# A change to a kernel

A Trainium2 kernel in Tile. Each change is traced through the code before it is run; then its result is given, and at the end why.

## The inputs

From the reference program:

~~~python
D_MODEL = 1024
BATCH = 1
SEQ = 512
DEPTH = 1
GRID_W = 64
HEAD_DIM = 64
N_Q_HEADS = 8
N_KV_HEADS = 2
Q_PER_KV = N_Q_HEADS // N_KV_HEADS
ATTN_WIDTH = N_Q_HEADS * HEAD_DIM
KV_WIDTH = N_KV_HEADS * HEAD_DIM
Q_BLOCK = 128
ROPE_THETA = 10000.0
AXIAL_DIM = HEAD_DIM // 2
SSD_D_INNER = D_MODEL
SSD_HEADDIM = 64
SSD_HEADS = SSD_D_INNER // SSD_HEADDIM
SSD_GROUPS = 2
SSD_HEADS_PER_GROUP = SSD_HEADS // SSD_GROUPS
SSD_STATE = 128
CONV_K = 5
CHUNK = 128
CONV_CH = SSD_D_INNER + 2 * SSD_GROUPS * SSD_STATE
N_BRANCH = 2
D_FF = ((8 * D_MODEL // 3 + 255) // 256) * 256
EPS = 1e-6
IN_SPLITS = (ATTN_WIDTH, KV_WIDTH, KV_WIDTH, SSD_D_INNER, CONV_CH, 2 * SSD_HEADS, N_BRANCH * D_MODEL)
D_IN_PROJ = sum(IN_SPLITS)
kernel_name = "hybrid_gqa_ssd_gated_sandwich_block"
_drawn_inputs = setup_inputs
def setup_inputs(seed: int = 0) -> dict:
    key = jax.random.key(seed)
    ks = jax.random.split(key, 24)
    L = DEPTH
    nrm = lambda k, shape, fan_in: jax.random.normal(k, shape, jnp.float32) * fan_in ** -0.5
    gain = lambda k, shape: 1.0 + 0.05 * jax.random.normal(k, shape, jnp.float32)
    dt0 = jnp.exp(jax.random.uniform(ks[6], (2, L, SSD_HEADS), jnp.float32, math.log(1e-3), math.log(1e-1)))
    dt_bias = dt0 + jnp.log(-jnp.expm1(-dt0))
    a_log = jnp.log(jax.random.uniform(ks[7], (2, L, SSD_HEADS), jnp.float32, 1.0, 16.0))
    return {
        "x": jax.random.normal(ks[0], (BATCH, SEQ, D_MODEL), jnp.float32),
        "w_in": nrm(ks[1], (L, D_MODEL, D_IN_PROJ), D_MODEL),
        "q_norm": gain(ks[2], (L, HEAD_DIM)),
        "k_norm": gain(ks[3], (L, HEAD_DIM)),
        "conv_w": nrm(ks[4], (L, CONV_K, CONV_CH), CONV_K),
        "conv_b": 0.02 * jax.random.normal(ks[5], (L, CONV_CH), jnp.float32),
        "dt_bias_f": dt_bias[0],
        "dt_bias_b": dt_bias[1],
        "a_log_f": a_log[0],
        "a_log_b": a_log[1],
        "d_skip": 1.0 + 0.1 * jax.random.normal(ks[8], (L, SSD_HEADS), jnp.float32),
        "ssd_norm": gain(ks[9], (L, SSD_D_INNER)),
        "w_attn_proj": nrm(ks[10], (L, ATTN_WIDTH, D_MODEL), ATTN_WIDTH),
        "w_ssd_proj": nrm(ks[11], (L, SSD_D_INNER, D_MODEL), SSD_D_INNER),
        "w_out": nrm(ks[12], (L, D_MODEL, D_MODEL), D_MODEL),
        "norm1_pre": gain(ks[13], (L, D_MODEL)),
        "norm1_post": gain(ks[14], (L, D_MODEL)),
        "norm2_pre": gain(ks[15], (L, D_MODEL)),
        "norm2_post": gain(ks[16], (L, D_MODEL)),
        "w_gate_up": nrm(ks[17], (L, D_MODEL, 2 * D_FF), D_MODEL),
        "w_down": nrm(ks[18], (L, D_FF, D_MODEL), D_FF),
    }
def setup_inputs(seed=0):
    import zlib
    import numpy as np
    out = dict(_drawn_inputs(seed))
    spreads = {}
    factors = {'q_norm': 8.0, 'k_norm': 8.0, 'conv_b': 2.845}
    for name, (base, spread) in spreads.items():
        noise = np.random.default_rng([zlib.crc32(name.encode()), seed]).standard_normal(out[name].shape)
        drawn = base * np.exp(spread * noise) if base else spread * noise
        out[name] = __import__('jax').numpy.asarray(drawn.astype(out[name].dtype))
    for name, factor in factors.items():
        out[name] = (out[name] * factor).astype(out[name].dtype)
    return out
~~~

## The kernel

This version passes the check below. Parts that the changes do not touch are left out, as marked.

~~~python
import numpy as np
from contextlib import ExitStack
from itertools import chain
import concourse.bass as bass
import concourse.tile as tile
from concourse import mybir
F32 = mybir.dt.float32
F32R = mybir.dt.float32r
BF16 = mybir.dt.bfloat16
I32 = mybir.dt.int32
U32 = mybir.dt.uint32
AF = mybir.ActivationFunctionType
ALU = mybir.AluOpType
AX = mybir.AxisListType
PSUM = bass.MemoryType.PSUM
DRAM = bass.MemoryType.DRAM
P = 128
D = 1024
S = 512
NT = S // P
KD = D // P
HD = 64
NQ = 8
NKV = 2
DFF = 2816
NF = DFF // P
EPS = 1e-6
NG = 2
XBH = 4
KVH = (0, 1, 3)
RBK = (5, 2)
RK = 5
XAT = (0, 0, 2, 4, 6, 8, 8, 8, 8)
EARLY = 2
PIN = 9
WARM = 9
AHEAD = 2
C_TRIF, C_TRIB, C_ID, C_DEL, C_END = 0, 128, 256, 384, 392
R_DTB, R_AL, R_D, R_QK, R_END = 0, 32, 64, 80, 336
BLOCKS = ("A11", "A12", "A22", "R1", "R2", "R3", "R4")
class Halves:
    def __init__(self, tiles):
        self.tiles = tiles
    def __getitem__(self, at):
        p, c = at
        i = c.start // 512
        return self.tiles[i][p, c.start - 512 * i : c.stop - 512 * i]
class Block:
    def __init__(self, ctx, tc, a, out):
        self.tc, self.nc, self.a, self.out = tc, tc.nc, a, out
        self.V, self.A, self.G, self.T = tc.nc.vector, tc.nc.scalar, tc.nc.gpsimd, tc.nc.tensor
        pool = lambda name, bufs, **kw: ctx.enter_context(tc.tile_pool(name=name, bufs=bufs, **kw))
        self.cp = pool("cp", 1)
        self.tp = pool("tp", 6)
        self.wp = pool("wp", 3)
        self.mp = pool("mp", 1)
        self.early = ExitStack()
        self.bp = self.early.enter_context(tc.tile_pool(name="bp", bufs=4))
        self.sp = self.early.enter_context(tc.tile_pool(name="sp", bufs=1))
        self.pp = pool("pp", 2, space=PSUM)
        self.dp = pool("dp", 1, space=DRAM)
        self.n = 0
        self.wseq, self.wraw, self.wready = self.weights(), [], []
    def nm(self, s):
        self.n += 1
        return f"{s}_{self.n}"
    SLOTS = {"x": 14, "z": 8, "q": 15, "t": 17, "e": 25}
    def slot(self, tag, shape, dt=F32, name="s"):
        pool = self.mp if tag == "t" else self.sp
        return pool.tile([P] + list(shape), dt, tag=tag, name=self.nm(name), bufs=self.SLOTS[tag])
    def const(self, shape, dt=F32, name="c"):
        n = self.nm(name)
        return self.cp.tile(list(shape), dt, tag=n, name=n)
    def tiny(self, n, name="t", dt=F32):
        return self.tp.tile([P, 16], dt, tag=name, name=self.nm(name))[:, :n]
    def ps(self, tag):
        return self.pp.tile([P, 512], F32, tag=tag, name=self.nm(tag))
    def load(self, dst, src):
        self.nc.sync.dma_start(dst, src)
    def weights(self):
        a = self.a
        for k0, kn in ((0, 3), (3, 3), (6, 2)):
            yield a["w_kv"][:, k0 : k0 + kn, :], kn * 288, "v" if k0 == 0 else "g"
        for j in range(12):
            yield a["w_xbc"][j], 1024, "g"
        for n in range(2):
            for i in range(4):
                yield a["w_z"][n, i], 1024, "g"
        for j in range(2 * KD):
            yield a["w_g"][j], 1024, "g"
        for j in range(KD):
# ... lines 92 to 96 left out
    def wload(self):
        c = next(self.wseq, None)
        if c is not None:
            src, n, lo = c
            raw = self.wp.tile([P, 1024], F32, tag="raw", name=self.nm("raw"))
            self.load(raw[:, :n], src)
            self.wraw.append((raw, n, lo))
    def wnext(self):
        while len(self.wready) <= AHEAD and self.presplit():
            pass
        return self.wready.pop(0)
    def presplit(self):
        if not self.wraw:
            self.wload()
        if not self.wraw:
            return False
        raw, n, lo = self.wraw.pop(0)
        e = self.V if lo == "v" else self.G
        h, l = (self.wp.tile([P, 1024], F32R, tag=s, name=self.nm(s), bufs=4) for s in ("whi", "wlo"))
        self.A.copy(h[:, :n], raw[:, :n])
        e.tensor_tensor(l[:, :n], raw[:, :n], h[:, :n].bitcast(F32), ALU.subtract)
        self.wready.append((h, l))
        return True
    def square_sum(self, dst, src, scale=1.0):
        j = self.tp.tile([P, 512], BF16, tag="junk", name=self.nm("junk"), bufs=1)
        self.A.activation(j, src, AF.Square, scale=scale, accum_out=dst)
    def row_rstd(self, ss, dst, sqrt=False):
        V = self.V
        s2 = ss.rearrange("p (t i) -> p t i", i=2)
        v = self.tiny(NT, "rv")
        V.tensor_tensor(v, s2[:, :, 0], s2[:, :, 1], ALU.add)
        V.tensor_scalar(v, v, 1.0 / D, EPS, ALU.mult, ALU.add)
        V.tensor_copy(dst, self.rsqrt(v, NT, sqrt))
        diag = self.slot("t", [NT, P], name="diag")
        for t in range(NT):
            V.tensor_scalar(diag[:, t], self.ident, dst[:, t : t + 1], None, ALU.mult)
        return diag.rearrange("p t s -> p (t s)")
    def spread(self, diag, bank, tag):
        p = self.ps(bank)
        self.T.matmul(p, self.ones, diag, start=True, stop=True)
        row = self.slot(tag, [S], name="row")
        self.A.copy(row, p)
        return row
    def mm3(self, o, lh, ll, rh, rl, first, last):
        self.T.matmul(o, ll, rh, start=first, stop=False)
        self.T.matmul(o, lh, rl, start=False, stop=False)
        self.T.matmul(o, lh, rh, start=False, stop=last)
    def hilo(self, hi, lo, src):
        self.last_hi = self.A.copy(hi, src)
        self.V.tensor_tensor(lo, src, hi.bitcast(F32), ALU.subtract)
    def rsqrt(self, v, n, sqrt=False):
        V = self.V
        nv, y, t = (self.tiny(n, s) for s in ("rn", "ry", "rt"))
        V.tensor_scalar(nv, v, -0.5, None, ALU.mult)
        if sqrt:
            self.last_sqrt = self.A.activation(t, v, AF.Sqrt)
            V.reciprocal(y, t)
        return self.newton(v, nv, y, t, 1 if sqrt else 3)
    def newton(self, v, nv, y, t, steps):
        V = self.V
        if steps > 1:
            yi = y.bitcast(I32)
            V.tensor_scalar(yi, v.bitcast(I32), 1, None, ALU.arith_shift_right)
            V.tensor_scalar(yi, yi, -1, 0x5F3759DF, ALU.mult, ALU.add)
        for _ in range(steps):
            if v.shape[-1] == 1:
                V.tensor_scalar(t, y, y, nv, ALU.mult, ALU.mult)
            else:
                V.tensor_tensor(t, y, y, ALU.mult)
                V.tensor_tensor(t, t, nv, ALU.mult)
            V.scalar_tensor_tensor(y, t, 1.5, y, ALU.add, ALU.mult)
        return y
    def rms_cols(self, halves, sqrt=False, scale=1.0):
        V, A = self.V, self.A
        ss = self.tiny(2, "ss")
        for i, h in enumerate(halves):
            self.square_sum(ss[:, i : i + 1], h, scale)
            if i == 0:
                V.tensor_scalar(ss[:, 0:1], ss[:, 0:1], 1.0 / D, EPS, ALU.mult, ALU.add)
        v = self.tiny(1, "rv")
        V.tensor_scalar(v, ss[:, 1:2], 1.0 / D, ss[:, 0:1], ALU.mult, ALU.add)
        return self.rsqrt(v, 1, sqrt)
    def gain(self, name, tag):
        g = []
        for i in range(2):
            t = self.slot(tag, [512], name="gn")
            self.load(t, self.a[name][i * 512 : i * 512 + 512].partition_broadcast(P))
            g.append(t)
        return g
    def setup(self):
        V, A, G, T, a = self.V, self.A, self.G, self.T, self.a
# ... lines 188 to 190 left out
        raws = [self.wp.tile([P, 1024], F32, tag="raw", name=self.nm("raw")) for _ in range(3)]
        raws.append(Halves([self.slot("q", [512], name="raw") for _ in range(2)]))
        wh, wl = ([self.wp.tile([P, 1024], F32R, tag=n, name=self.nm(n), bufs=4) for _ in range(4)] for n in ("whi", "wlo"))
        gcol = self.const([P, KD], name="gcol")
        self.cst = cst = self.const([P, C_END], name="cst")
        self.ident = cst[:, C_ID : C_ID + P]
        half = lambda w, k: w[k // 2][:, k % 2 * 512 : k % 2 * 512 + 512]
        for k in range(KD):
            xT.append(self.slot("t", [S], name="xT"))
            self.load(xT[k], a["xT"][k * P : k * P + P])
            if k == 0:
                self.load(gcol, a["norm1_pre"])
            self.load(half(raws, k), a["w_q"][k // 2, :, k % 2 * 512 : k % 2 * 512 + 512])
            if k == 4:
                self.load(self.ident, a["cst"][:, C_ID : C_ID + P])
            for t, i in xs[XAT[k] : XAT[k + 1]]:
                self.load(x[t][i], a["x"][t * P : t * P + P, i * 512 : i * 512 + 512])
        for _ in range(3):
            self.wload()
        self.ones = self.const([P, P], name="ones")
        self.rstd = self.const([P, NT], name="rstd")
        ss = self.tiny(2 * NT, "ss")
        engines = {getattr(mybir.EngineType, n) for n in ("PE", "Activation", "DVE", "Pool")}
        with self.tc.manual_schedule(engines=engines):
            V.memset(self.ones, 1.0)
            A.activation(self.tiny(1, "rt"), self.ones[:, 0:1], AF.Sqrt)
            warm = self.ps("sa")
            for _ in range(WARM):
                T.matmul(warm[:, :P], self.ones, self.ones, start=True, stop=True)
            pq = [self.ps(("sc", "mm")[t % 2]) for t in range(NT)]
            for k in range(KD):
                xh.append(self.slot("q", [S], F32R, "xh"))
                xl.append(self.slot("x", [S], F32R, "xl"))
                A.mul(xh[k], xT[k], gcol[:, k : k + 1])
# ... lines 225 to 231 left out
            rb = self.ps("sa")
# ... lines 233 to 238 left out
        self.hT = [[self.bp.tile([P, 4, S], F32R, tag="b8", name=self.nm("hT")) for _ in range(2)] for _ in range(2)]
        q = [self.slot("t", [512], name="q") for _ in range(NT)]
        rbs = self.slot("t", [S], name="rbs")
        first = A.copy(rbs, rb)
# ... lines 243 to 269 left out
        return q
    def hk(self, T2, k, sl=slice(0, S)):
        return T2[0][k // 4][:, k % 4, sl], T2[1][k // 4][:, k % 4, sl]
    def rope_tables(self):
        V = self.V
# ... lines 275 to 280 left out
        for j, sc in ((0, HD ** -0.5), (1, 1.0)):
# ... lines 282 to 284 left out
        self.kT = [[self.slot("q", [S], F32R, "kT") for _ in range(2)] for _ in range(NKV)]
    def head_squares(self, src, i):
        sq = self.slot("t", [512], name="sq")
        self.A.activation(sq, src, AF.Square)
        self.V.tensor_reduce(self.hr[0][:, 8 * i : 8 * i + 8], self.hv(sq), AX.X, ALU.add)
    def head_rstd(self):
        ss, nv, y, t = self.hr
        self.V.tensor_scalar(ss, ss, 1.0 / HD, EPS, ALU.mult, ALU.add)
        self.V.tensor_scalar(nv, ss, -0.5, None, ALU.mult)
        self.newton(ss, nv, y, t, 3)
        self.hr = y
    def head_rope(self, src, cos, sin, nh, r):
        V = self.V
        n = nh * HD
        h3 = lambda z: z.rearrange("p (h d) -> p h d", h=nh)
        v5 = lambda z: z.rearrange("p (h e b d) -> p h e b d", h=nh, e=2, b=2)
        b1, b2 = self.slot("t", [n], name="b1"), self.slot("t", [n], name="b2")
        V.tensor_tensor(h3(b1), h3(src), cos, ALU.mult)
        for b in range(2):
            self.G.tensor_tensor(v5(b2)[:, :, :, b], v5(src)[:, :, :, 1 - b], sin(b), ALU.mult)
        V.tensor_tensor(b1, b1, b2, ALU.add)
        V.tensor_tensor(h3(b1), h3(b1), r.unsqueeze(2).to_broadcast([P, nh, HD]), ALU.mult)
        return h3(b1)
    def trr(self, dst, src):
        self.T.transpose(dst.bitcast(F32R), src, self.identr)
    def qrope(self, qs):
        V, A = self.V, self.A
# ... lines 312 to 322 left out
    def q_transposed(self, sts):
        V, A = self.V, self.A
        for h in range(NQ):
            p = self.ps("sb")
            for t in range(NT):
                self.trr(p[:, t * P : t * P + P], sts[t][h // 4][:, h % 4].rearrange("p e d -> p (e d)"))
            qT = self.slot("q", [S], F32R, "qT")
            (A.copy if h % 2 else V.tensor_copy)(qT, p)
            self.qT.append(qT)
    def kvproj(self):
        V, A, T, a = self.V, self.A, self.T, self.a
# ... lines 334 to 342 left out
        pks = [self.ps(tag) for tag in ("sb", "sb", "sa", "sa")]
# ... lines 344 to 354 left out
    def krope(self, kk):
        V, A = self.V, self.A
# ... lines 357 to 363 left out
        for half in range(2):
# ... lines 365 to 370 left out
    def k_transposed(self, sts):
        V, A = self.V, self.A
        for half in range(2):
            for e in range(2):
                p = self.ps("sb")
                for i in range(4):
                    self.trr(p[:, i * P : i * P + P], sts[half][e][:, i].rearrange("p e d -> p (e d)"))
                p4 = p.rearrange("p (t g s) -> p t g s", t=2, g=2)
                for g in range(NKV):
                    dst = self.kT[g][e][:, half * 256 : half * 256 + 256].rearrange("p (t s) -> p t s", t=2)
                    (A.copy if g else V.tensor_copy)(dst, p4[:, :, g])
    def decays(self):
        V, A, T = self.V, self.A, self.T
        new = lambda name: self.const([P, NT, 32], name=name)
        packs = []
        def tmp(name):
            i = len(packs) % 4
            if i == 0:
                packs.append(self.slot("t", [4, NT, 32], name="dk"))
            else:
                packs.append(packs[-1])
            return packs[-1][:, i]
# ... lines 393 to 396 left out
        A.activation(u, ax, AF.Exp, scale=-1.0)
# ... lines 398 to 414 left out
        p = self.ps("sc")
        af, ab = (z.rearrange("p (c h) -> p c h", c=NT) for z in (tmp("ab").rearrange("p c h -> p (c h)")[:, i : i + 64] for i in (0, 64)))
# ... lines 417 to 439 left out
        for st, src, j, o in ((stl, v, 2, 0), (str_, fg, 0, 2)):
# ... lines 441 to 447 left out
            p = self.ps("sc")
# ... lines 449 to 451 left out
    def xbc(self):
        V, A, T, a = self.V, self.A, self.T, self.a
# ... lines 454 to 457 left out
        for j in range(12):
            wh, wl = self.wnext()
            p = self.ps(("mm", "sc")[j // 2 % 2])
# ... lines 461 to 478 left out
            else:
                self.CT.append(u)
    def x_transposed(self, half, us):
        for c in range(NT):
            p = self.ps("sa")
            for i, u in enumerate(us):
                self.T.transpose(p[:, i * P : i * P + P], u[:, c * P : c * P + P], self.ident)
            (self.A.copy if c % 2 else self.V.tensor_copy)(self.xs[c][half], p)
    def b_transposed(self, u):
        p = self.ps("sa")
        for c in range(NT):
            self.T.transpose(p[:, c * P : c * P + P], u[:, c * P : c * P + P], self.ident)
        b = self.slot("x", [NT, P], name="Bt")
        self.A.copy(b, p.rearrange("p (c n) -> p c n", c=NT))
        self.Bt.append(b)
    def chan_major(self, p, wh, wl, hT, sl=slice(0, S), ks=range(KD), first=True, last=True):
        ks = list(ks)
        for k in ks:
            hh, hl = self.hk(hT, k, sl)
            c = slice(k * P, k * P + P)
            self.mm3(p[:, sl], wh[:, c], wl[:, c], hh, hl, first and k == ks[0], last and k == ks[-1])
# ... lines 500 to 504 left out
                p = self.ps("mm")
# ... lines 506 to 514 left out
    def softmax_rows(self, h):
        V, A, T = self.V, self.A, self.T
# ... lines 517 to 519 left out
            ps = self.ps("sa")
# ... lines 521 to 533 left out
    def transpose_probs(self, prs):
        pt = []
        for k in range(NT):
            pp = self.ps("sb")
            for t in range(NT):
                self.T.transpose(pp[:, t * P : t * P + P], prs[t][:, k * P : k * P + P], self.ident)
            d = self.slot("t", [S], name="pt")
            (self.A.copy if k % 2 else self.V.tensor_copy)(d, pp)
            pt.append(d)
        return pt
# ... lines 544 to 553 left out
                po = self.ps("sc")
# ... lines 555 to 563 left out
    def attn_proj(self):
        self.at = []
        for j in range(KD):
            wh, wl = self.wnext()
            p = self.ps("mm")
            for k in range(4):
                c = slice(k * P, k * P + P)
                self.mm3(p, wh[:, c], wl[:, c], *self.aT[k], k == 0, k == 3)
            at = self.slot("t", [S], name="at")
            self.A.copy(at, p)
            self.at.append(at)
    def spill(self, p):
        st = self.tp.tile([P, S], F32, tag="spill", name=self.nm("spill"), bufs=2)
        self.A.copy(st, p)
        n = self.nm("spd")
        d = self.dp.tile([P, S], F32, tag=n, name=n)
        self.load(d, st)
        return d
    def gates(self, js):
        for j in js:
            wh, wl = self.wnext()
            p = self.ps("mm")
            self.chan_major(p, wh, wl, self.hT)
            self.g_d[j] = self.spill(p)
            yield 5.2
    @staticmethod
    def hv(t):
        return t.rearrange("p (h d) -> p h d", h=8)
    def bch(self, t, c, d, g):
        return t[:, c, d * 16 + g * 8 : d * 16 + g * 8 + 8].unsqueeze(2).to_broadcast([P, 8, HD])
    def step(self, H, c, d, g):
        xw = self.slot("t", [512], name="xw")
        self.V.tensor_tensor(self.hv(xw), self.hv(self.xs[c][g]), self.bch(self.wst, c, d, g), ALU.mult)
        p = self.ps("sb")
        self.T.matmul(p, self.Bt[g][:, c], xw, start=True, stop=True)
        n = self.slot("t", [512], name="H")
        if H is None:
            self.A.copy(n, p)
        else:
            self.G.tensor_tensor(self.hv(n), self.hv(H), self.bch(self.dec, c, d, g), ALU.mult)
            self.V.tensor_tensor(n, n, p, ALU.add)
        return n
    def ssd_pre(self, c, g):
        V, A, T = self.V, self.A, self.T
        cc = slice(c * P, c * P + P)
        pcb = self.ps("sb")
        T.matmul(pcb[:, :P], self.BT[g][:, cc], self.CT[g][:, cc], start=True, stop=True)
        cb = self.slot("t", [2, P], name="cb")
        A.copy(cb[:, 0], pcb[:, :P])
        V.tensor_tensor(cb[:, 1], cb[:, 0], self.ident, ALU.mult)
        cd = self.tiny(1, "cd")
        V.tensor_reduce(cd, cb[:, 1], AX.X, ALU.add)
# ... lines 616 to 619 left out
    def ssd_decay(self, c, g, b, cb):
        V, A, T = self.V, self.A, self.T
# ... lines 622 to 626 left out
        r = self.R[c, b]
        pf, pb = self.ps("sa"), self.ps("sa")
        for p, d in ((pf, 0), (pb, 1)):
            rr = slice(d * 64 + g * 32, d * 64 + g * 32 + 32)
            T.matmul(p, self.lT[rr, c], r[rr], start=True, stop=True)
        E = self.slot("t", [4, P], name="E")
        pf4 = pf.rearrange("p (h l) -> p h l", h=4)
# ... lines 634 to 637 left out
    def ssd_combine(self, c, g, yd, dcol, H):
        V, G, T = self.V, self.G, self.T
        y = self.slot("q", [512], name="y")
        G.tensor_tensor(self.hv(y), self.hv(self.xs[c][g]), dcol.unsqueeze(2).to_broadcast([P, 8, HD]), ALU.mult)
        for d in range(2):
            if H[d] is None:
                continue
            po = self.ps("sb")
            T.matmul(po, self.CT[g][:, c * P : c * P + P], H[d], start=True, stop=True)
            t1 = self.slot("q", [512], name="t1")
            V.tensor_tensor(self.hv(t1), self.hv(po), self.bch(self.ecs, c, d, g), ALU.mult)
# ... lines 649 to 652 left out
    def ssd(self):
        V, T = self.V, self.T
        self.R = {}
        self.zss = self.const([P, 2 * NT], name="zss")
        hb = [[None, None] for _ in range(NT)]
        for c in range(NT - 1, 0, -1):
            for g in range(2):
                hb[c - 1][g] = self.step(hb[c][g], c, 1, g)
                yield 0.9
        hf = [None, None]
        units = [(c, g, b) for c in range(NT) for g in range(2) for b in range(2)]
        pre, E = {}, {}
        def ahead(i):
            if i < len(units):
                c, g, b = units[i]
                if b == 0:
                    pre[c, g] = self.ssd_pre(c, g)
                E[i] = self.ssd_decay(c, g, b, pre[c, g][0])
        ahead(0)
        for i, (c, g, b) in enumerate(units):
            ahead(i + 1)
            if b == 0:
                yd = self.ps("sc")
            for j in range(4):
                h = 4 * b + j
                T.matmul(yd[:, h * HD : h * HD + HD], E[i][:, j], self.xs[c][g][:, h * HD : h * HD + HD], start=True, stop=True)
            yield 1.6
            if b == 1:
# ... lines 681 to 688 left out
    def ssd_transposed(self):
        self.yT = [[self.bp.tile([P, 4, S], F32R, tag="b8", name=self.nm("yT")) for _ in range(2)] for _ in range(2)]
        for k in range(KD):
            p = self.ps(("sa", "sb")[k // 2 % 2])
            for c in range(NT):
                self.T.transpose(p[:, c * P : c * P + P], self.z[c][k // 4][:, (k % 4) * P : (k % 4) * P + P], self.ident)
            hi, lo = self.hk(self.yT, k)
            g = self.gssd[:, k : k + 1]
            self.A.mul(hi, p, g)
            self.V.scalar_tensor_tensor(lo, p, g, hi.bitcast(F32), ALU.mult, ALU.subtract)
    def y_rstd(self):
        diag = self.row_rstd(self.zss, self.rstd)
        self.ry = self.spread(diag, "sb", "t")
    def mix(self):
        V, A, G = self.V, self.A, self.G
        self.mT = []
        for j in range(KD):
            wh, wl = self.wnext()
            p = self.ps(("mm", "sc")[j % 2])
            self.chan_major(p, wh, wl, self.yT)
            ga, gs = (self.slot("q", [S], name=n) for n in ("ga", "gs"))
            at = self.at[j]
            for dst, src in ((ga, self.g_d[j]), (gs, self.g_d[KD + j])):
                self.load(dst, src)
            A.activation(ga, ga, AF.Sigmoid)
            A.activation(gs, gs, AF.Sigmoid)
# ... lines 715 to 717 left out
            V.tensor_tensor(gs, gs, at, ALU.add)
            hi, lo = self.slot("t", [S], F32R, "mTh"), self.slot("t", [S], F32R, "mTl")
            self.hilo(hi, lo, gs)
            self.mT.append((hi, lo))
    def banks8(self):
        return [[self.ps(tag) for _ in range(2)] for tag in ("sa", "sb", "mm", "sc")]
    def token_major8(self, nk, ntail, lhs, epilogue):
        po = self.banks8()
        w = []
        def one(k, t, n):
            hh, hl = lhs(k)
            wh, wl = w[k]
            tok, c = slice(t * P, t * P + P), slice(n * 512, n * 512 + 512)
            self.mm3(po[t][n], hh[:, tok], hl[:, tok], wh[:, c], wl[:, c], k == 0, k == nk - 1)
        for k in range(nk):
            w.append(self.wnext())
            if k < nk - ntail:
                for t in range(NT):
                    for n in range(2):
                        one(k, t, n)
        rest = None
        for t in range(NT):
            for n in range(2):
                for k in range(nk - ntail, nk):
                    one(k, t, n)
            if rest:
                rest()
            rest = epilogue(t, po[t])
        return rest
    def out_proj(self):
        V, A, G, T = self.V, self.A, self.G, self.T
        self.blk = {n: [self.sp.tile([P, 4, 256], F32R, tag="A", name=self.nm(n), bufs=14) for _ in range(2)] for n in BLOCKS}
        g1, g2 = self.gain("norm1_post", "e"), self.gain("norm2_pre", "e")
        self.x2_d = []
        self.xss = self.const([P, 2 * NT], name="xss")
        plain = {}
        def part(name, t, src, lo):
            hi, l = (b[:, :, t % 2 * P : t % 2 * P + P] for b in self.blk[name])
            s4 = src.rearrange("p (k s) -> p k s", k=4)
            A.copy(hi, s4)
            lo.tensor_tensor(l, s4, hi.bitcast(F32), ALU.subtract)
        def blocks(m, t):
            p = []
            for i in range(2):
                p.append(self.ps(("sa", "sb", "mm", "sc")[t]))
                for k in range(4):
                    T.transpose(p[i][:, k * P : k * P + P], m[i][:, k * P : k * P + P], self.ident)
            if t < 2:
                for i in range(2):
                    part(("A11", "A12")[i], t, p[i], V)
                    f = self.slot("e", [512], name="af")
                    A.copy(f, p[i])
                    plain[t, i] = f
                return
            a11, a12 = plain[t - 2, 0], plain[t - 2, 1]
            r = {n: self.slot("e", [512], name=n) for n in ("R1", "R2", "R3", "R4")}
            V.tensor_tensor(r["R3"], a11, p[0], ALU.subtract)
            part("R3", t, r["R3"], G)
            V.tensor_copy(r["R2"], p[0])
            V.tensor_tensor(r["R1"], p[1], r["R2"], ALU.subtract)
            V.scalar_tensor_tensor(r["R2"], r["R1"], -1.0, a11, ALU.mult, ALU.subtract)
            V.scalar_tensor_tensor(r["R4"], r["R2"], -1.0, a12, ALU.mult, ALU.subtract)
            part("R4", t, r["R4"], V)
            part("R2", t, r["R2"], G)
            part("A22", t, p[1], V)
            part("R1", t, r["R1"], G)
        def epilogue(t, po):
            x = [self.slot("e", [512], name="xr") for _ in range(2)]
            for i in range(2):
                self.load(x[i], self.a["x"][t * P : t * P + P, i * 512 : i * 512 + 512])
            m = [self.slot("e", [512], name="m") for _ in range(2)]
            r = self.rms_cols(po, sqrt=True)
            for i in range(2):
                V.tensor_tensor(m[i], po[i], g1[i], ALU.mult)
            for i in range(2):
                V.scalar_tensor_tensor(x[i], m[i], r, x[i], ALU.mult, ALU.add)
            n = self.nm("x2d")
            d = self.dp.tile([P, D], F32, tag=n, name=n)
            for i in range(2):
                self.load(d[:, i * 512 : i * 512 + 512], x[i])
            self.x2_d.append(d)
            for i in range(2):
                V.tensor_tensor(m[i], x[i], g2[i], ALU.mult)
            for i in range(2):
                self.square_sum(self.xss[:, 2 * t + i : 2 * t + i + 1], x[i])
            return lambda: blocks(m, t) if t != 2 else late.append((m, t))
        late = []
        rest = self.token_major8(KD, 4, lambda k: self.mT[k], epilogue)
        return (lambda: blocks(*late[0])), rest
    def product(self, dst, w, a, start):
        ah, al = self.blk[a]
        for k in range(4):
            c = slice(k * P, k * P + P)
            for i, (x, y) in enumerate(((w[1][:, c], ah), (w[0][:, c], al), (w[0][:, c], ah))):
                self.T.matmul(dst, x, y[:, k], start=start and k == 0 and i == 0, stop=k == 3 and i == 2, skip_group_check=True)
    def ffn(self, blocks2, blocks3):
        V, A, G = self.V, self.A, self.G
        self.act = []
        def prepare(j):
            raw = [self.wp.tile([P, 1024], F32, tag="raw", name=self.nm("raw")) for _ in range(2)]
            for i in range(2):
                self.load(raw[i], self.a["w_gu"][j, i])
            b11, b12, b22, b21 = raw[0][:, :512], raw[0][:, 512:], raw[1][:, :512], raw[1][:, 512:]
            w = {}
            def split(src, dst, lo):
                A.copy(dst[0], src)
                lo.tensor_tensor(dst[1], src, dst[0].bitcast(F32), ALU.subtract)
            w["B11"] = [self.slot("e", [512], F32R, "b11") for _ in range(2)]
            wide = [[self.wp.tile([P, 1024], F32R, tag=s, name=self.nm(s), bufs=4) for s in ("whi", "wlo")] for _ in range(3)]
            for n, (i, c) in {"B22": (0, 0), "B21": (0, 1), "P1": (1, 0), "P3": (1, 1), "P2": (2, 0), "P4": (2, 1)}.items():
                w[n] = [t[:, c * 512 : c * 512 + 512] for t in wide[i]]
            p = {n: self.slot("e", [512], name=n) for n in ("P1", "P2", "P3", "P4")}
            G.tensor_tensor(p["P3"], b12, b22, ALU.add)
            G.tensor_tensor(p["P1"], b11, b12, ALU.add)
            split(raw[1], wide[0], V)
            split(b11, w["B11"], V)
            V.tensor_tensor(p["P2"], p["P1"], b22, ALU.add)
            V.tensor_tensor(p["P4"], p["P2"], b21, ALU.add)
            for n in ("P3", "P2", "P4", "P1"):
                split(p[n], w[n], V)
            return w
        rb = None
        ready, late = [], None
        def finish(j, w, u, x7, pw, g):
            self.product(u[:, :256], w["P1"], "R1", False)
            up = self.slot("e", [512], name="up")
            A.copy(up[:, :256], pw[:, :256])
            V.tensor_tensor(up[:, :256], up[:, :256], u[:, :256], ALU.add)
            V.tensor_tensor(up[:, 256:], x7, u[:, :256], ALU.add)
            V.tensor_tensor(g, g, rb, ALU.mult)
            A.activation(g, g, AF.Silu)
            act = self.slot("t" if j < self.SLOTS["t"] else "e", [S], name="act")
            V.scalar_tensor_tensor(act, up, -1.0, g, ALU.mult, ALU.mult)
            self.act.append(act)
        first = []
        for j in range(2):
            w = prepare(j)
            v, u = self.ps("sb"), self.ps("sa")
            self.product(v[:, :256], w["B21"], "A12", True)
            if j == 0:
                blocks2()
            self.product(u[:, :256], w["B11"], "A11", True)
            first.append((w, v, u))
        blocks3()
        rb = self.spread(self.row_rstd(self.xss, self.rstd, sqrt=True), "mm", "e")
        for j in range(NF):
            if j < 2:
                w, v, u = first[j]
            else:
                w = prepare(j)
                v, u = self.ps("sb"), self.ps("sa")
                self.product(v[:, :256], w["B21"], "A12", True)
                self.product(u[:, :256], w["B11"], "A11", True)
            if late:
                finish(*late)
            g = self.slot("e", [512], name="g")
            A.copy(g[:, :256], v[:, :256])
            V.tensor_tensor(g[:, :256], g[:, :256], u[:, :256], ALU.add)
            px, pw = self.ps("sc"), self.ps("mm")
            self.product(px[:, :256], w["P3"], "R3", True)
            x7 = self.slot("e", [256], name="x7")
            A.copy(x7, px[:, :256])
            self.product(pw[:, :256], w["B22"], "R4", True)
            self.product(u[:, :256], w["P2"], "R2", False)
            self.product(px[:, :256], w["P4"], "A22", False)
            A.copy(g[:, 256:], px[:, :256])
            V.tensor_tensor(g[:, 256:], g[:, 256:], u[:, :256], ALU.add)
            late = (j, w, u, x7, pw, g)
        finish(*late)
    def down(self):
        V, A = self.V, self.A
        g = self.gain("norm2_post", "e")
        self.wseq = ((self.a["w_dn"][j], 1024, "v") for j in range(NF))
        split = {}
        def lhs(k):
            for i in range(k // 2 * 2, min(k // 2 * 2 + 4, NF), 2):
                if i not in split:
                    split[i] = hi, lo = [self.sp.tile([P, 2, S], F32R, tag="A", name=self.nm(n), bufs=14) for n in ("ach", "acl")]
                    for e in range(2):
                        A.copy(hi[:, e], self.act[i + e])
                        V.tensor_tensor(lo[:, e], self.act[i + e], hi[:, e].bitcast(F32), ALU.subtract)
            return [h[:, k % 2] for h in split[k // 2 * 2]]
        def epilogue(t, po):
            x = [self.slot("e", [512], name="x2") for _ in range(2)]
            for i in range(2):
                self.load(x[i], self.x2_d[t][:, i * 512 : i * 512 + 512])
            m = [self.slot("e", [512], name="o") for _ in range(2)]
            r2 = self.rstd[:, t : t + 1]
            r = self.rms_cols(po, sqrt=True, scale=r2)
            V.tensor_tensor(r, r, r2, ALU.mult)
            for i in range(2):
                V.tensor_tensor(m[i], po[i], g[i], ALU.mult)
            for i in range(2):
                V.scalar_tensor_tensor(m[i], m[i], r, x[i], ALU.mult, ALU.add)
                self.load(self.out[t * P : t * P + P, i * 512 : i * 512 + 512], m[i])
        self.token_major8(NF, 4, lhs, epilogue)
    @staticmethod
    def weave(main, main_us, fill, fill_us):
        done = at = 0.0
        for us in main:
            at += us
            while done / fill_us < at / main_us:
                n = next(fill, None)
                if n is None:
                    break
                done += n
        for _ in fill:
            pass
    def run(self):
# ... lines 927 to 929 left out
        self.xbc()
        with self.tc.issue_after(self.tap[PIN].ins):
            ks = self.krope(kk)
            qs = self.qrope(qs)
        self.g_d = [None] * (2 * KD)
        fill = chain(self.zproj(), self.gates(range(NG)))
        self.k_transposed(ks)
        for _ in range(EARLY):
# ... lines 938 to 940 left out
        self.weave(self.attention(), 46.0, fill, 5.2 * (8 + NG - EARLY))
        with self.tc.issue_after(self.last_exp.ins):
            for z in self.z:
                for i in range(2):
                    self.A.activation(z[i], z[i], AF.Silu)
        self.weave(self.ssd(), 41.0, self.gates(range(NG, 2 * KD)), 5.2 * (2 * KD - NG))
        self.ssd_transposed()
# ... lines 948 to 951 left out
        with self.tc.tile_pool(name="lp", bufs=1, reuse_waits="tile") as self.sp:
            self.feed_forward()
    def feed_forward(self):
        with self.tc.manual_schedule(engines={mybir.EngineType.PE}):
            self.ffn(*self.out_proj())
        self.down()
def shape_constants():
    i = np.arange(P)
    c = np.zeros((P, C_END), np.float32)
    c[:, C_TRIF : C_TRIF + P] = i[:, None] <= i[None, :]
    c[:, C_TRIB : C_TRIB + P] = i[:, None] >= i[None, :]
    c[:, C_ID : C_ID + P] = i[:, None] == i[None, :]
    c[:, C_DEL : C_DEL + 8] = ((i[:, None] % 64) // 4) % 8 == np.arange(8)[None, :]
    return c
def rope_tables():
    f = np.float32
    half = HD // 2
    inv = f(10000.0) ** (-np.arange(0, half, 2, dtype=f) / f(half))
    tok = np.arange(S)
    ang = [(tok // 64).astype(f)[:, None] * inv[None], (tok % 64).astype(f)[:, None] * inv[None]]
    cos = np.concatenate([np.cos(ang[0])] * 2 + [np.cos(ang[1])] * 2, 1)
    sin = np.concatenate([-np.sin(ang[0]), np.sin(ang[0]), -np.sin(ang[1]), np.sin(ang[1])], 1)
    lay = lambda tab: tab.reshape(NT, P, HD).transpose(1, 0, 2)
    return np.stack([lay(cos), lay(sin)], 1).astype(f)
def lay_out(inputs):
    g = {n: np.asarray(v)[0] for n, v in inputs.items()}
    w = g["w_in"]
    q, kv, z, xbc, dt, gt = (w[:, s] for s in (slice(0, 512), slice(512, 768), slice(768, 1792), slice(1792, 3328),
                                               slice(3328, 3360), slice(3360, 5408)))
    def rows(m, n, kk):
        K, N = m.shape
        return m.reshape(K // (P * kk), kk, P, N // n, n).transpose(3, 0, 2, 1, 4).reshape(N // n, K // (P * kk), P, kk * n)
    def pairs(m):
        gt, up = m[:NF], m[NF:]
        first, second = np.concatenate([gt[..., :512], up[..., :512]], 2), np.concatenate([up[..., 512:], gt[..., 512:]], 2)
        return np.stack([first, second], 1)
    swap = np.arange(HD).reshape(2, 2, 16)[:, ::-1].reshape(HD)
    r = [g["dt_bias_f"], g["dt_bias_b"], g["a_log_f"], g["a_log_b"], g["d_skip"],
         g["q_norm"], g["q_norm"][swap], g["k_norm"], g["k_norm"][swap]]
    conv = np.concatenate([g["conv_w"], g["conv_b"][None]], 0)
    o = {
        "x": g["x"],
# ... lines 994 to 1005 left out
        "w_gu": pairs(rows(g["w_gate_up"], P, KD)[:, 0]),
        "w_dn": g["w_down"].reshape(NF, P, D),
    }
    o["xT"] = g["x"].T
    for n in ("norm1_pre", "ssd_norm"):
        o[n] = g[n].reshape(KD, P).T
    for n in ("norm1_post", "norm2_pre", "norm2_post"):
        o[n] = g[n]
    return {n: np.ascontiguousarray(v) for n, v in o.items()}
def kernel(**inputs):
    import concourse.bacc as bacc
# ... lines 1017 to 1019 left out
    for n, v in lay_out(inputs).items():
        arrays[f"in_{n}"] = v
        a[n] = nc.dram_tensor(f"in_{n}", v.shape, mybir.dt.from_np(v.dtype), kind="ExternalInput").ap()
    out = nc.dram_tensor("out_0", (S, D), F32, kind="ExternalOutput").ap()
    with tile.TileContext(nc) as tc, ExitStack() as ctx:
        Block(ctx, tc, a, out).run()
    r = run_bass_kernel_spmd(nc, [arrays], core_ids=[0])
    return r.results[0]["out_0"].reshape(1, S, D)
~~~

## The check

Each version is built for the chip and then run in the instruction-level simulator with its race detector on. The run must end, and the outputs must be finite and agree with the reference within bounds. A version can fail by a data race, a semaphore race, a deadlock, NaN or inf, wrong values, a read of memory that it has not written, or a refusal by the build. The simulator fills memory that was never written with NaN and refuses most reads of bytes that still belong to an earlier tile. Tile gives a tile its slot at its first write; tiles of one tag take their slots in the order in which the code first writes them, while other ready work may be reordered; a deadlock over slots is found when the kernel is built.

## Change 1, to the kernel above

~~~diff
--- before.py
+++ after.py
@@ -37,7 +37,7 @@
 AHEAD = 2
 C_TRIF, C_TRIB, C_ID, C_DEL, C_END = 0, 128, 256, 384, 392
 R_DTB, R_AL, R_D, R_QK, R_END = 0, 32, 64, 80, 336
-BLOCKS = ("A11", "A12", "A22", "R1", "R2", "R3", "R4")
+NPLAIN = 3
 class Halves:
     def __init__(self, tiles):
         self.tiles = tiles
@@ -64,7 +64,7 @@
     def nm(self, s):
         self.n += 1
         return f"{s}_{self.n}"
-    SLOTS = {"x": 14, "z": 8, "q": 15, "t": 17, "e": 25}
+    SLOTS = {"x": 14, "z": 8, "q": 15, "t": 17, "e": 21}
     def slot(self, tag, shape, dt=F32, name="s"):
         pool = self.mp if tag == "t" else self.sp
         return pool.tile([P] + list(shape), dt, tag=tag, name=self.nm(name), bufs=self.SLOTS[tag])
@@ -746,41 +746,42 @@
         return rest
     def out_proj(self):
         V, A, G, T = self.V, self.A, self.G, self.T
-        self.blk = {n: [self.sp.tile([P, 4, 256], F32R, tag="A", name=self.nm(n), bufs=14) for _ in range(2)] for n in BLOCKS}
+        self.h2T = [[self.sp.tile([P, 4, S], F32R, tag="h", name=self.nm("h2T"), bufs=4) for _ in range(2)] for _ in range(2)]
+        half = lambda i, t: [x[i][:, :, t * 256 : t * 256 + 256] for x in self.h2T]
+        self.blk = {"A11": half(0, 0), "A12": half(1, 0), "A22": half(1, 1)}
+        for n in ("R1", "R2", "R3", "R4"):
+            self.blk[n] = [self.sp.tile([P, 4, 256], F32R, tag="R", name=self.nm(n), bufs=8) for _ in range(2)]
         g1, g2 = self.gain("norm1_post", "e"), self.gain("norm2_pre", "e")
         self.x2_d = []
         self.xss = self.const([P, 2 * NT], name="xss")
         plain = {}
-        def part(name, t, src, lo):
-            hi, l = (b[:, :, t % 2 * P : t % 2 * P + P] for b in self.blk[name])
-            s4 = src.rearrange("p (k s) -> p k s", k=4)
-            A.copy(hi, s4)
-            lo.tensor_tensor(l, s4, hi.bitcast(F32), ALU.subtract)
         def blocks(m, t):
-            p = []
-            for i in range(2):
-                p.append(self.ps(("sa", "sb", "mm", "sc")[t]))
+            ps = [self.ps(("sa", "sb", "mm", "sc")[t]) for _ in range(2)]
+            for i, p in enumerate(ps):
                 for k in range(4):
-                    T.transpose(p[i][:, k * P : k * P + P], m[i][:, k * P : k * P + P], self.ident)
-            if t < 2:
-                for i in range(2):
-                    part(("A11", "A12")[i], t, p[i], V)
-                    f = self.slot("e", [512], name="af")
-                    A.copy(f, p[i])
-                    plain[t, i] = f
-                return
-            a11, a12 = plain[t - 2, 0], plain[t - 2, 1]
-            r = {n: self.slot("e", [512], name=n) for n in ("R1", "R2", "R3", "R4")}
-            V.tensor_tensor(r["R3"], a11, p[0], ALU.subtract)
-            part("R3", t, r["R3"], G)
-            V.tensor_copy(r["R2"], p[0])
-            V.tensor_tensor(r["R1"], p[1], r["R2"], ALU.subtract)
+                    T.transpose(p[:, k * P : k * P + P], m[i][:, k * P : k * P + P], self.ident)
+                p4 = p.rearrange("p (k s) -> p k s", k=4)
+                self.hilo(self.h2T[0][i][:, :, t * P : t * P + P], self.h2T[1][i][:, :, t * P : t * P + P], p4)
+            for i, p in enumerate(ps):
+                if t < 2:
+                    plain[t, i] = self.slot("e", [512], name="af")
+                    A.copy(plain[t, i], p)
+                else:
+                    plain[t, i] = p
+        def combine(t):
+            a11, a12, a21, a22 = plain[t - 2, 0], plain[t - 2, 1], plain[t, 0], plain[t, 1]
+            r = {n: self.slot("e", [512], name=n) for n in ("R3", "R2", "R1")}
+            V.tensor_tensor(r["R3"], a11, a21, ALU.subtract)
+            A.copy(r["R2"], a21)
+            V.tensor_tensor(r["R1"], a22, r["R2"], ALU.subtract)
             V.scalar_tensor_tensor(r["R2"], r["R1"], -1.0, a11, ALU.mult, ALU.subtract)
-            V.scalar_tensor_tensor(r["R4"], r["R2"], -1.0, a12, ALU.mult, ALU.subtract)
-            part("R4", t, r["R4"], V)
-            part("R2", t, r["R2"], G)
-            part("A22", t, p[1], V)
-            part("R1", t, r["R1"], G)
+            r["R4"] = a12
+            V.scalar_tensor_tensor(a12, r["R2"], -1.0, a12, ALU.mult, ALU.subtract)
+            for n, lo in (("R3", G), ("R4", V), ("R2", G), ("R1", V)):
+                hi, l = (b[:, :, t % 2 * P : t % 2 * P + P] for b in self.blk[n])
+                s4 = r[n].rearrange("p (k s) -> p k s", k=4)
+                A.copy(hi, s4)
+                lo.tensor_tensor(l, s4, hi.bitcast(F32), ALU.subtract)
         def epilogue(t, po):
             x = [self.slot("e", [512], name="xr") for _ in range(2)]
             for i in range(2):
@@ -803,20 +804,38 @@
             return lambda: blocks(m, t) if t != 2 else late.append((m, t))
         late = []
         rest = self.token_major8(KD, 4, lambda k: self.mT[k], epilogue)
-        return (lambda: blocks(*late[0])), rest
+        return (lambda: blocks(*late[0])), rest, combine
     def product(self, dst, w, a, start):
         ah, al = self.blk[a]
         for k in range(4):
             c = slice(k * P, k * P + P)
             for i, (x, y) in enumerate(((w[1][:, c], ah), (w[0][:, c], al), (w[0][:, c], ah))):
                 self.T.matmul(dst, x, y[:, k], start=start and k == 0 and i == 0, stop=k == 3 and i == 2, skip_group_check=True)
-    def ffn(self, blocks2, blocks3):
+    def ffn(self, blocks2, blocks3, combine):
         V, A, G = self.V, self.A, self.G
         self.act = []
+        def raws(j):
+            raw = [self.wp.tile([P, 1024], F32, tag="raw", name=self.nm("raw")) for _ in range(2)]
+            for i in range(2):
+                self.load(raw[i], self.a["w_gu"][j, i])
+            return raw
+        def prepare_plain(j):
+            w = {}
+            raw = raws(j)
+            for n, (i, c) in {"B11": (0, 0), "B12": (0, 1), "B21": (1, 1), "B22": (1, 0)}.items():
+                w[n] = hi, lo = [self.slot("t", [512], F32R, s) for s in ("ph", "pl")]
+                A.copy(hi, raw[i][:, c * 512 : c * 512 + 512])
+                V.tensor_tensor(lo, raw[i][:, c * 512 : c * 512 + 512], hi.bitcast(F32), ALU.subtract)
+            return w
+        def plainly(p, w, u, sl):
+            for i in range(2):
+                wh, wl = w[f"B{i + 1}{u + 1}"]
+                for k in range(4):
+                    c = slice(k * P, k * P + P)
+                    self.mm3(p[:, sl], wh[:, c], wl[:, c], self.h2T[0][i][:, k, sl], self.h2T[1][i][:, k, sl],
+                             i == 0 and k == 0, i == 1 and k == 3)
         def prepare(j):
-            raw = [self.wp.tile([P, 1024], F32, tag="raw", name=self.nm("raw")) for _ in range(2)]
-            for i in range(2):
-                self.load(raw[i], self.a["w_gu"][j, i])
+            raw = raws(j)
             b11, b12, b22, b21 = raw[0][:, :512], raw[0][:, 512:], raw[1][:, :512], raw[1][:, 512:]
             w = {}
             def split(src, dst, lo):
@@ -836,38 +855,57 @@
             for n in ("P3", "P2", "P4", "P1"):
                 split(p[n], w[n], V)
             return w
-        rb = None
-        ready, late = [], None
+        rb = late = None
+        def activate(j, up, sign, g):
+            V.tensor_tensor(g, g, rb, ALU.mult)
+            A.activation(g, g, AF.Silu)
+            act = self.slot("t" if j < self.SLOTS["t"] else "e", [S], name="act")
+            V.scalar_tensor_tensor(act, up, sign, g, ALU.mult, ALU.mult)
+            self.act.append(act)
         def finish(j, w, u, x7, pw, g):
             self.product(u[:, :256], w["P1"], "R1", False)
             up = self.slot("e", [512], name="up")
             A.copy(up[:, :256], pw[:, :256])
             V.tensor_tensor(up[:, :256], up[:, :256], u[:, :256], ALU.add)
             V.tensor_tensor(up[:, 256:], x7, u[:, :256], ALU.add)
-            V.tensor_tensor(g, g, rb, ALU.mult)
+            activate(j, up, -1.0, g)
+        first, whole = [], slice(0, S)
+        for j in range(2):
+            w = prepare_plain(j)
+            ps = [self.ps("sa" if j == 0 else "sb") for _ in range(2)]
+            for u in range(2):
+                plainly(ps[u], w, u, slice(0, 256))
+            first.append((w, ps))
+            (blocks2, blocks3)[j]()
+        last_hi = self.last_hi
+        for w, ps in first:
+            for u in range(2):
+                plainly(ps[u], w, u, slice(256, S))
+        diag = self.row_rstd(self.xss, self.rstd, sqrt=True)
+        for t in (2, 3):
+            combine(t)
+        rb = self.spread(diag, "mm", "e")
+        for j in range(NPLAIN):
+            if j < 2:
+                w, ps = first[j]
+            else:
+                with self.tc.issue_after(last_hi.ins):
+                    w = prepare_plain(j)
+                ps = [self.ps("sa") for _ in range(2)]
+                for u in range(2):
+                    plainly(ps[u], w, u, whole)
+            g = self.slot("e", [512], name="g")
+            V.tensor_tensor(g, ps[0], rb, ALU.mult)
             A.activation(g, g, AF.Silu)
-            act = self.slot("t" if j < self.SLOTS["t"] else "e", [S], name="act")
-            V.scalar_tensor_tensor(act, up, -1.0, g, ALU.mult, ALU.mult)
+            act = self.slot("t", [S], name="act")
+            V.tensor_tensor(act, g, ps[1], ALU.mult)
             self.act.append(act)
-        first = []
-        for j in range(2):
-            w = prepare(j)
+        for j in range(NPLAIN, NF):
+            with self.tc.issue_after(last_hi.ins):
+                w = prepare(j)
             v, u = self.ps("sb"), self.ps("sa")
             self.product(v[:, :256], w["B21"], "A12", True)
-            if j == 0:
-                blocks2()
             self.product(u[:, :256], w["B11"], "A11", True)
-            first.append((w, v, u))
-        blocks3()
-        rb = self.spread(self.row_rstd(self.xss, self.rstd, sqrt=True), "mm", "e")
-        for j in range(NF):
-            if j < 2:
-                w, v, u = first[j]
-            else:
-                w = prepare(j)
-                v, u = self.ps("sb"), self.ps("sa")
-                self.product(v[:, :256], w["B21"], "A12", True)
-                self.product(u[:, :256], w["B11"], "A11", True)
             if late:
                 finish(*late)
             g = self.slot("e", [512], name="g")
@@ -892,7 +930,7 @@
         def lhs(k):
             for i in range(k // 2 * 2, min(k // 2 * 2 + 4, NF), 2):
                 if i not in split:
-                    split[i] = hi, lo = [self.sp.tile([P, 2, S], F32R, tag="A", name=self.nm(n), bufs=14) for n in ("ach", "acl")]
+                    split[i] = hi, lo = [self.sp.tile([P, 2, S], F32R, tag="R", name=self.nm(n), bufs=8) for n in ("ach", "acl")]
                     for e in range(2):
                         A.copy(hi[:, e], self.act[i + e])
                         V.tensor_tensor(lo[:, e], self.act[i + e], hi[:, e].bitcast(F32), ALU.subtract)
~~~

### Trace

1. Hunks in order.
 - `BLOCKS` goes and `NPLAIN = 3` comes.
 - `SLOTS["e"]` drops from 25 to 21.
 - `out_proj`: tag "A" (14 × 4 KiB) is replaced by tag "h" (4 tiles `[P, 4, S]`) and tag "R" (8 tiles). A11, A12 and A22 become views of `h2T`. `blocks` keeps PSUM for t ≥ 2, and `combine` is new. A third return value is added.
 - `ffn`: `raws`, `prepare_plain` (8 "t" tiles) and `plainly` (`mm3` into "sa"/"sb") are new. `activate` is split out of `finish`. Blocks j = 0..2 run plainly, and the rest start at `NPLAIN`. `issue_after(last_hi.ins)` is added.
 - `down`: ach/acl move to tag "R", 8 slots.

2. Space in `lp`. Before: 14 × 4 KiB + 25 × 2 KiB = 57344 + 51200 = 108544 bytes per partition. After: 4 × 8192 + 8 × 4096 + 21 × 2048 = 32768 + 32768 + 43008 = 108544. The sum is unchanged, and `mp` and `wp` keep their tags and sizes.

3. Views. `half(i, t)` gives `[h2T[0][i][:, :, 256t:256t+256], h2T[1][i][...]]`, that is hi then lo, as `ah, al = self.blk[a]` expects. A11 = half(0, 0), A12 = half(1, 0) and A22 = half(1, 1): tokens 256..511 with channel half 1, which the old code filled from `p[1]` at t = 2, 3. The writer is `hilo(self.h2T[0][i][:, :, t*P : t*P+P], ...)` for all t = 0..3 and i = 0, 1. Every column is therefore written before a full read.

4. Weight names. `pairs` packs first = gate[:512] | up[:512] and second = up[512:] | gate[512:]. The map B11 (0,0), B12 (0,1), B21 (1,1), B22 (1,0) gives gate-low, up-low, gate-high, up-high. `plainly` with u = 0 uses B11 and B21 (gate), and with u = 1 B12 and B22 (up). Column k*128 of a half meets `h2T[.][i][:, k]`, channel 512i + 128k. The contraction is right.

5. Sign and scale. In the plain path g = gate·rb, Silu, then `act = g * ps[1]`: the up value is positive and carries no rstd. The old path negates an `up` that is minus the true one, and leaves rstd to `down` through `scale=r2` and `r*r2`. Both kinds of block therefore agree. `activate` receives -1.0 from `finish`. Acts are appended 0, 1, 2, then 3.. through `late`, and the last `finish(*late)` appends 21; `lhs` finds them in index order.

6. `combine` algebra. R3 = a11 − a21. R2 first holds a21, R1 = a22 − R2, R2 = −R1 − a11, R4 = −R2 − a12. These are the old formulas. R4 overwrites a12 element for element, and nothing reads the old a12 later: combine(2) uses plain[0, 1], combine(3) plain[1, 1]. Each VectorE instruction has at most one PSUM input: `a11, a21` is SBUF with PSUM, and `a22, r["R2"]` PSUM with SBUF. This meets the Trainium skill's PSUM page, which says a second PSUM tensor input is read as zeros. The GpSimd operands, R3 and R2 with their hi parts, are all SBUF.

7. PSUM banks. `banks8` uses two each of sa, sb, mm, sc. blocks(0) and blocks(1) reuse sa and sb. j = 0 then takes both sa after blocks(0)'s hilo and `A.copy`, and blocks2 takes both mm. j = 1 takes both sb, and blocks3 both sc. mm and sc stay held as `plain[2, i]` and `plain[3, i]`. Is any bank asked for before its holder can go? `spread(diag, "mm", "e")` needs one mm bank, freed by combine(2), which runs on VectorE and ScalarE and needs only transposes already issued. j = 2 takes sa after act0 is written; j = 3 takes sb after act1, sa after j = 2, and sc and mm after combine and spread. PE order is fixed here, and each needed reader depends only on earlier PE work. No cycle.

8. Two groups in one bank. For j = 0, `plainly(ps[u], w, u, slice(0, 256))` starts and stops a group, and later slice(256, S) starts another in the same bank. By the PSUM page `first_mm` clears bits and not data, so the finished left half stays. The two groups are never open together: the first ends with `i == 1 and k == 3`. The first call reads tokens 0..255, written by blocks(0) and blocks(1). The second call comes after `(blocks2, blocks3)[j]()` has run for both j.

9. "t" slots (17). Out of `mix` come 16 mT tiles, free when the last `token_major8` matmul ends. In first-write order come ph/pl of j = 0 (8), of j = 1 (8), then diag: 17. act0 is the next and needs one of these tiles to be released; w0's last reads are the second-half matmuls, issued before `row_rstd`. act1 follows likewise. prepare_plain(2) takes 8 beside act0 and act1, leaving room for act2. Does act0 wait on something behind prepare_plain(2)? It needs ps[0], ps[1] and rb, all earlier. Acts 3..16 reach exactly 17 live, with diag and all ph/pl gone by then.

10. "e" slots (21). First writes: gains 4, x0/m0 4 (8), af 2 (10), x1/m1 (14), af 2 (16), x2/m2 (20), x3/m3 (24). The last four need three reuses. x0 is done after its store, squares and multiply, and m0 after the blocks(0) transposes; both precede epilogue 3. Then combine takes 3 + 3 with only the 4 af tiles still needed, and rb follows. In a middle trip, j = 10: prepare 6, rb 1, previous g and x7 2, up 1, g and x7 2, so 12. In the last trip acts 17..20 add 4 and act21 one more, so 17, under 21. `down` has 2 gains, at most 5 acts, and x and m tiles. It fits.

11. "R" slots (8) in `down`. R1..R4 hi and lo are read until the last `product(..., "R1", False)`, which precedes `down`. A pair takes 2 slots, and `lhs(0)` splits pairs 0 and 2: 4 tiles. `lhs(2)` adds pair 4, with pair 0 already used. The tail k = 18..21 holds pairs 18 and 20, 4 tiles, to the end. 8 is enough.

12. wp slots. `raws` takes 2 "raw" of 3; the second call waits for splits of the first, which read only raw and write "t". Wide whi/wlo start at j = 3 with `late` None, the same state the old loop met at its start; B22/B21 of one block free before the next block's later wide tiles are needed, and `finish` precedes the uses that follow. No block.

13. `issue_after(last_hi.ins)`. `last_hi` is set by `hilo` to the ScalarE copy of t = 3, i = 1, taken after blocks3. Edges run from later ScalarE copies in prepare_plain(2) and prepare(j ≥ 3) back to it. That copy needs blocks3's transposes on PE, which wait only for m3 and the sc banks, never for j ≥ 2. No loop arises.

14. Names. `combine` is the third value of `out_proj` and the third parameter of `ffn`. `rb` is assigned in `ffn` before `activate` is called. `BLOCKS` and `part` have no printed use left. The left-out lines around `run` and the earlier phases cannot be checked for either name.

15. Weighing. No fault stands. The riskiest new access is the second `start=True` group in banks whose left half is already finished; it closes on the completed first group and on bits being cleared rather than data. The tightest resource is "t", 8 + 8 + 1 = 17, closed by w0's reads preceding act0. The forecast is a pass, with remaining doubt in slot handling at build.

Verdict before the run: it passes the check (chance of passing: 85 in 100).

### Result

The version passed the check. It also gave the right result on a Trainium2 chip.

## Why change 1 passed

A near version deadlocked:

~~~text
DeadlockException: Deadlock detected!
Tile raw_1100_4722 (needed by I-4724, InstDMACopy from kernel.py::79) is waiting for a slot of tag 'raw' of pool 'wp' (bufs=3); all of that tag's slots are held by raw_1085_4646, raw_1086_4647, raw_1099_4721.
Tile mm_1073_4600 (needed by I-4601, InstMatmult from kernel.py::136) is waiting for a slot of tag 'mm' of pool 'pp' (bufs=2); all of that tag's slots are held by mm_1052_4388, mm_1053_4389.
If the tiles on a line above must be live at the same time, raise bufs= for their tag or give some of them another tag.
  line 1061, in kernel: with tile.TileContext(nc) as tc, ExitStack() as ctx:
~~~

From that version to this one:

~~~diff
--- before.py
+++ after.py
@@ -882,7 +882,8 @@
             for u in range(2):
                 plainly(ps[u], w, u, slice(256, S))
-        rb = self.spread(self.row_rstd(self.xss, self.rstd, sqrt=True), "mm", "e")
+        diag = self.row_rstd(self.xss, self.rstd, sqrt=True)
         for t in (2, 3):
             combine(t)
+        rb = self.spread(diag, "mm", "e")
         for j in range(NPLAIN):
             if j < 2:
~~~

The easiest place to break was `rb = self.spread(diag, "mm", "e")`, written after `combine(t)`. `blocks2` leaves both "mm" banks held as `plain[2, i]`, and only `combine(2)` lets them go. `spread` needs one of these banks for its matmul, then writes `row` into an "e" slot. `combine(2)` also first-writes three "e" tiles: R3, R2 and R1.

In the near version `spread` stood before `combine`, so `row` came before R3 in the first-write order of tag "e". The ring is: `row` waits for the matmul, the matmul for an "mm" bank, the bank for `combine(2)`, and R3 for `row`. The message shows I-4601, an `InstMatmult`, waiting for "mm" with both slots held. The "e" link is not in the message; it follows from the stated rule that tiles of one tag are first written in code order. The "raw" line is likely a consequence: the splits of j = 2 need "t" slots whose order follows act0, and act0 needs `rb`.

Moving `spread` below the loop lets both `combine` calls come first; splitting off `diag` leaves `row_rstd` above them. `combine(2)` then waits for nothing that `spread` writes, so the bank can be released before `spread` needs it.

The trace in hindsight. Step 7 came nearest, naming the "mm" bank and `combine(2)`, but it closed on an incomplete reason. Step 7, "needs only transposes already issued": `combine(2)` also needs the af tiles and three "e" slots, and the order of that tag is what closed the near version's ring. The same step's "runs on VectorE and ScalarE" leaves out the GpSimd subtractions for R3 and R2, though these do not read the bank. Step 10 noted that "rb follows" without joining it to the bank. Step 13, "wait only for m3 and the sc banks": the PE order also puts them behind j = 1's first-half matmuls; no ring results. Step 15 ranked the PSUM groups and "t" highest and did not see how near this ring lay. The result settles its slot doubt, and the chip run its PSUM doubt for this input. Step 14 rested partly on left-out lines.

To carry over. When a change keeps PSUM banks held until a later step, check that no earlier-written user of those banks also first-writes a tile of a tag which the releasing step needs, since the order within that tag can close a ring even with slots free.
